# A change to a kernel

A Trainium2 kernel in raw Bass. Each change is traced through the code before it is run; then its result is given, and at the end why.

## The inputs

From the reference program:

~~~python
D_MODEL = 1024
BATCH = 1
SEQ = 512
DEPTH = 1
CHUNK = 64
CONV_CH = 512
CONV_WIDTH = 31
N_HEADS = 8
HEAD_DIM = 64
N_KV = 2
ATTN_W = N_HEADS * HEAD_DIM
IDX_HEADS = 8
IDX_DIM = 32
TOPK_MAX = 256
Q_BLOCK = 128
REL_BUCKETS = 32
REL_MAX_DIST = 128
N_GROUPS = 4
EXPERTS_PER_GROUP = 8
N_EXPERTS = N_GROUPS * EXPERTS_PER_GROUP
EXPERT_FF = 256
TOP_IN_GROUP = 2
EPS = 1e-6
SPLITS = (2 * CONV_CH, ATTN_W, N_KV * HEAD_DIM, N_KV * HEAD_DIM,
          IDX_HEADS * IDX_DIM, IDX_DIM, IDX_HEADS, D_MODEL, D_MODEL)
IN_COLS = 2 * CONV_CH + ATTN_W + 2 * N_KV * HEAD_DIM + IDX_HEADS * IDX_DIM + IDX_DIM + IDX_HEADS + 2 * D_MODEL
kernel_name = "hybrid_conv_dsa_hmoe_block"
_drawn_inputs = setup_inputs
def setup_inputs(seed: int = 0) -> dict:
    key = jax.random.key(seed)
    ks = jax.random.split(key, 24)
    nrm = lambda k, shape, scale: jax.random.normal(k, shape, jnp.float32) * scale
    D = D_MODEL
    return {
        "x": nrm(ks[0], (BATCH, SEQ, D), 1.0),
        "g_mix": 1.0 + nrm(ks[1], (DEPTH, D), 0.01),
        "w_in": nrm(ks[2], (DEPTH, D, IN_COLS), D ** -0.5),
        "conv_w": nrm(ks[3], (DEPTH, CONV_WIDTH, CONV_CH), CONV_WIDTH ** -0.5),
        "conv_b": nrm(ks[4], (DEPTH, CONV_CH), 0.01),
        "conv_ln_g": 1.0 + nrm(ks[5], (DEPTH, CONV_CH), 0.01),
        "conv_ln_b": nrm(ks[6], (DEPTH, CONV_CH), 0.01),
        "w_conv_out": nrm(ks[7], (DEPTH, CONV_CH, D), CONV_CH ** -0.5),
        "w_attn_out": nrm(ks[8], (DEPTH, ATTN_W, D), ATTN_W ** -0.5),
        "w_out": nrm(ks[9], (DEPTH, D, D), D ** -0.5),
        "rel_bias": nrm(ks[10], (REL_BUCKETS, N_HEADS), 0.5),
        "g_ffn": 1.0 + nrm(ks[11], (DEPTH, D), 0.01),
        "w_group_router": nrm(ks[12], (DEPTH, D, N_GROUPS), D ** -0.5),
        "b_group_router": nrm(ks[13], (DEPTH, N_GROUPS), 0.01),
        "w_expert_router": nrm(ks[14], (DEPTH, N_GROUPS, D, EXPERTS_PER_GROUP), D ** -0.5),
        "b_expert_router": nrm(ks[15], (DEPTH, N_GROUPS, EXPERTS_PER_GROUP), 0.01),
        "w_e_gate": nrm(ks[16], (DEPTH, N_EXPERTS, D, EXPERT_FF), D ** -0.5),
        "w_e_up": nrm(ks[17], (DEPTH, N_EXPERTS, D, EXPERT_FF), D ** -0.5),
        "w_e_down": nrm(ks[18], (DEPTH, N_EXPERTS, EXPERT_FF, D), EXPERT_FF ** -0.5),
        "g_final": 1.0 + nrm(ks[19], (D,), 0.01),
    }
def setup_inputs(seed=0):
    import zlib
    import numpy as np
    out = dict(_drawn_inputs(seed))
    spreads = {}
    factors = {'conv_ln_g': 16.42,
     'conv_ln_b': 15.753,
     'b_group_router': 23.119,
     'b_expert_router': 15.564,
     'g_final': 32.144,
     'g_mix': 3.13,
     'conv_b': 2.685,
     'g_ffn': 5.189}
    for name, (base, spread) in spreads.items():
        noise = np.random.default_rng([zlib.crc32(name.encode()), seed]).standard_normal(out[name].shape)
        drawn = base * np.exp(spread * noise) if base else spread * noise
        out[name] = __import__('jax').numpy.asarray(drawn.astype(out[name].dtype))
    for name, factor in factors.items():
        out[name] = (out[name] * factor).astype(out[name].dtype)
    return out
~~~

## The kernel

This version passes the check below. Parts that the changes do not touch are left out, as marked.

~~~python
from contextlib import ExitStack
import numpy as np
import concourse.bass as bass
from concourse import mybir
F32 = mybir.dt.float32
BF16 = mybir.dt.bfloat16
F32R = mybir.dt.float32r
I32 = mybir.dt.int32
U32 = mybir.dt.uint32
ALU = mybir.AluOpType
ACT = mybir.ActivationFunctionType
AX = mybir.AxisListType.X
P = 128
BANK = 512
# ... lines 15 to 20 left out
BIG_ROW = 4096
# ... lines 22 to 31 left out
def spread(ap, axis, n):
    shape = list(ap.shape)
    shape.insert(axis, n)
    return ap.unsqueeze(axis).to_broadcast(shape)
def build(nc, x, g_mix, w_in, conv_w, conv_b, conv_ln_g, conv_ln_b, w_conv_out, w_attn_out, w_out,
          rel_bias, g_ffn, w_gr, b_gr, w_er, b_er, w_e_gate, w_e_up, w_e_down, g_final, out):
    _, T, D = x.shape
    TB = T // P
    KD = D // P
    C = conv_w.shape[2]
    CC = C // P
    TAPS = conv_w.shape[1]
    PAD = TAPS - 1
    H = rel_bias.shape[1]
# ... lines 46 to 55 stand in the diff
    QI0 = 2 * C + H * HEAD_DIM + 2 * P
    KI0 = QI0 + IH * ID
    GATE0 = KI0 + ID + IH
# ... lines 59 to 64 stand in the diff
            return ctx.enter_context(nc.sbuf_tensor(name, shape, dt))
        def sem(name):
            return ctx.enter_context(nc.semaphore(name))
        bank = [ctx.enter_context(nc.psum_tensor(f"bank{i}", [P, BANK], F32)) for i in range(8)]
# ... lines 69 to 73 left out
        region = [r0, r1]
        win = [r0[:, s * 2048:(s + 1) * 2048].rearrange("p (k n) -> p k n", k=KD) for s in range(2)]
        relu = r0[:, 4096:8192].rearrange("p (u n) -> p u n", u=8)
        prob = [r0[:, 4096 + s * 2048:6144 + s * 2048].rearrange("p (r n) -> p r n", r=4) for s in range(2)]
        wao = r0[:, 0:4096].rearrange("p (k n) -> p k n", k=CC)
        wco = r0[:, 8192:12288].rearrange("p (k n) -> p k n", k=CC)
# ... lines 80 to 86 stand in the diff
        gates_at = nc.sbuf_base - 4 * 2 * KD * T
        gA, gB = gates[:, 0:KD, :], gates[:, KD:2 * KD, :]
        h2row = gates[:, 0:KD, :].rearrange("p k n -> p (k n)").rearrange("p (b n) -> p b n", b=TB)
        def part(name, shape, at_):
            return nc.alloc_sbuf_tensor_at(name, shape, F32R, offset=at_).ap()
        h_hi = part("h_hi", [P, KD, T], r0_at + 4 * 8192)
        h_lo = part("h_lo", [P, KD, T], r1_at + 4 * 4096)
        w_part = part("w_part", [P, 2, 2, 1024], r1_at + 4 * 8192)
        qi_part = part("qi_part", [P, 2, 2, T], gates_at)
        ki_part = part("ki_part", [P, 2, T], gates_at + 4 * 2048)
        o_part = part("o_part", [P, 2, CC, T], r0_at + 4 * 4096)
        s_part = part("s_part", [P, 2, CC, T], r1_at + 4 * 4096)
# ... lines 99 to 115 stand in the diff
        qT = sb("qT", [P, CC, T])
        oT = qT[:, :, :]
        g_bc = qT[:, :, :].rearrange("p k n -> p (k n)").rearrange("p (u n) -> p u n", u=2)
        kT = sb("kT", [P, 2, T])
        vrow = sb("v_rows", [P, TB, P])
        glu = sb("glu", [P, CC, PAD + T])
        bm = sb("bm", [P, 4, T])
        score, work = bm[:, 2, :], bm[:, 3, :]
        vT, wiT = bm[:, 1, :], bm[0:IH, 0, :]
        mask = sb("mask", [P, 1280])
        MOFF = [0, 128, 384, 768]
        ident = sb("ident", [P, P])
# ... lines 128 to 137 stand in the diff
        cv = sb("cv", [P, CC, TAPS + 3])
        gmix = gflat[:, 4096:5120]
        relbT = sb("relbT", [H, 32])
        gdist = sb("gdist", [H, 640])
        wsm = gflat[:, 5120:5120 + KD * NSMALL].rearrange("p (k n) -> p k n", k=KD)
# ... lines 143 to 156 left out
        def piece(words):
            cut[0] += words
            return gluf[:, cut[0] - words:cut[0]]
# ... lines 160 to 166 left out
        Mtot = mask[:, 896:912].bitcast(BF16)
        big = piece(4 * TB * NE).rearrange("p (u c b e) -> p u c b e", u=2, c=2, b=TB)
        cnt = sb("cnt", [P, NE])
        cnti = sb("cnti", [P, NE], I32)
        nseg = sb("nseg", [P, PAIRS])
        tend = sb("tend", [P, PAIRS])
        hib = sb("hib", [P, NE])
        tab = sb("tab", [P, PAIRS + 1], I32)
        posc = sb("posc", [P, 2 * TB])
        hic = sb("hic", [P, 2 * TB])
        posi = sb("posi", [P, 2 * TB], I32)
# ... lines 178 to 186 stand in the diff
        toki = sb("toki", [P, MAXT], I32)
        sidx = sb("sidx", [P, MAXT], U32)
        gidx = sb("gidx", [P, MAXT + RING + 1], U32)
        carrier = sb("carrier", [P, 6])
        gi1 = sb("gi1", [P, RING], U32)
        si1 = sb("si1", [P, RING], U32)
# ... lines 193 to 209 left out
        gathered = [sem(f"gathered{u}") for u in range(RING)]
        scattered = [sem(f"scattered{u}") for u in range(RING)]
        ld_y = [sem(f"ld_y{b}") for b in range(TB)]
        st_out = sem("st_out")
        names = """consts_ready ss_done var_ready rstd_ready h_ready cv_mm cv_ev xt_mm hhi_ready hlo_ready
            g_ready w_hi w_lo unit_mm unit_ev index_lo glu_done conv_step vt_mm vt_ev ix_mm ix_relu ix_acc
            mask_ready conv_ready ln_mm yc_ready sq_ready lnvar_ready lnstd_ready z_ready silu_ready s_hi s_lo
            bm_ready qk_mm lg_done nm_ready ex_done ri_ready p_ready pt_mm pt_ev pv_mm ot_ev o_hi o_lo gate_ready branch_ev
            merged m_hi m_lo wo_mm wo_ev h2_ready x2_mm x2_ev wr_ready
            rt_mm exp_in exp_out m_ready rank_mm oh_ready tab_mm tab_ready gu_half gu_mm silu_g hid_ready
            hidT_mm hidT_ev y_mm yev_a yev_v xg_mm xtev_a xtev_v idx_copy y_add o_scaled o_half o_ready dve_chain pool_chain
            ys_free rows_ready xg_ready sidx_copy""".split()
        S = {n: sem(n) for n in names}
        block = ctx.enter_context(nc.Block())
        pair_col = [c * P for c in (14, 12, 8, 10, 0, 2, 4, 6)] + [GATE0 + D + 2 * P * i for i in range(4)] \
            + [GATE0 + 2 * P * i for i in range(4)]
# ... lines 226 to 231 left out
        def unit_raw(u):
# ... lines 233 to 240 left out
            hf, kp = divmod(u - WO0, 4)
            return wout[hf][:, 2 * kp:2 * kp + 2, :]
        def unit_part(u, part_):
            raw = unit_raw(u)
            k, n = raw.shape[1], raw.shape[2]
            if u >= WO1:
# ... lines 247 to 252 stand in the diff
        for i in range(len(attn)):
            units_a.append(nxt)
# ... lines 255 to 260 left out
        def wo_bank(hf, b):
            return 2 + b if hf else (6, 7, 0, 1)[b]
        w_in2 = w_in[0].rearrange("(p k) n -> p k n", k=KD)
        @block.sync
        def _(sp):
# ... lines 266 to 268 left out
            for p in range(len(pair_col)):
# ... lines 270 to 272 left out
                if p == 1:
# ... lines 274 to 280 left out
                    sp.dma_start(br[:, 0:NG], b_gr.to_broadcast([P, NG])).then_inc(ld_router, 16)
                    sp.dma_start(br[:, NG:LW], b_er.rearrange("a g e -> a (g e)").to_broadcast([P, NE]))\
                        .then_inc(ld_router, 16)
                if p == 3:
                    sp.wait_ge(S["g_ready"], 1)
                    sp.dma_start(bias_dram, spread(gdist[:], 1, P)).then_inc(st_bias, 16)
# ... lines 287 to 296 left out
            for hf, before_ in ((0, CO0), (1, WO0)):
                sp.wait_ge(S["w_lo"], before_)
                sp.dma_start(wout[hf], wo_in[:, :, hf * BANK:(hf + 1) * BANK]).then_inc(ld_wout[hf], 16)
            sp.wait_ge(S["o_lo"], CC)
            sp.dma_start(g_bc[:, 0, :], g_ffn.to_broadcast([P, D])).then_inc(ld_gbc, 16)
# ... lines 302 to 344 stand in the diff
            for b in range(TB):
                if b == 2:
                    sp.wait_ge(S["xtev_a"], tiles + 1)
                    sp.wait_ge(S["xtev_v"], tiles + 1)
                for c in range(2):
                    sp.dma_start(yrow[:, 2 * ((b + 2) % TB) + c, :], y_dram[c * T + b * P:c * T + (b + 1) * P, :])\
                        .then_inc(ld_y[b], 16)
            for b in range(TB):
                sp.wait_ge(S["o_ready"], b + 1)
                if b < TB - 1:
                    sp.wait_ge(S["o_half"], b + 1)
# ... lines 356 to 358 left out
        def _(pool):
            g = nc.gpsimd
            done = [0]
            def link(ins):
                done[0] += 1
                ins.then_inc(S["pool_chain"], 1)
                pool.wait_ge(S["pool_chain"], done[0])
            for name in ("hid_ready", "hidT_mm", "hidT_ev", "yev_a", "yev_v") + ("ys_free",) * RING:
                pool.sem_inc(S[name], 1)
            g.memset(mhalf[:], -0.5)
            link(g.memset(ident[:], 0.0))
            link(g.affine_select(out=ident[:], in_=ident[:], compare_op=ALU.not_equal, fill=1.0, base=0,
                                 pattern=[[-1, P]], channel_multiplier=1))
# ... lines 372 to 377 left out
            for b in range(TB):
                pool.wait_ge(S["var_ready"], b + 1)
                g.tensor_tensor(rs[:, 0, b:b + 1], ss[:, 0, b:b + 1], mhalf[:], ALU.pow)\
# ... lines 381 to 392 stand in the diff
            def split_lo(u):
                pool.wait_ge(S["w_hi"], u + 1)
                g.tensor_tensor(unit_part(u, 1), unit_raw(u), unit_part(u, 0).bitcast(F32), ALU.subtract)\
                    .then_inc(S["w_lo"], 1)
            def bias_mask(i):
# ... lines 398 to 405 left out
                for r in range(4):
                    g.tensor_tensor(bm[:, r, 0:n], bias[:, 4 * gr + r, T - n:T], mask[:, MOFF[b]:MOFF[b] + n],
                                    ALU.add).then_inc(S["bm_ready"], 1)
# ... lines 409 to 427 left out
            pool.wait_ge(S["tab_ready"], 1)
            def hold(n, free=None):
# ... lines 430 to 437 stand in the diff
                g.tensor_copy(gi1[:, u:u + 1], gidx[:, bass.ds(t, 1)] if not isinstance(t, int) else gidx[:, t:t + 1])\
# ... lines 439 to 445 stand in the diff
            gather(1, 1)
            pool.wait_ge(gathered[0], 16)
# ... lines 448 to 453 left out
            gather(RING, 0)
            with pool.Fori(0, MAXT // RING) as i:
                for q in range(RING):
                    t = RING * i + q
                    with pool.If(t < tiles):
# ... lines 459 to 463 left out
                        gather(t + (RING + 1), (q + 1) % RING)
                        if q == RING - 1:
                            pool.wait_ge(scattered[0], 16 * i + 16)
                            hold(2, S["ys_free"])
                        else:
                            with pool.If(i > 0):
                                pool.wait_ge(scattered[q + 1], 16 * i)
                                hold(2, S["ys_free"])
                        hold(1)
                        g.tensor_copy(si1[:, q:q + 1], sidx[:, bass.ds(t, 1)]).then_inc(S["sidx_copy"], 1)
                        pool.wait_ge(S["sidx_copy"], t + 1)
# ... lines 475 to 481 stand in the diff
            for b in range(TB):
                pool.wait_ge(S["var_ready"], 2 * TB + b + 1)
                g.tensor_tensor(rs[:, 2, b:b + 1], ss[:, 2, b:b + 1], mhalf[:], ALU.pow)\
                    .then_inc(S["rstd_ready"], 1)
                if b:
                    pool.wait_ge(S["o_scaled"], b)
                    g.tensor_tensor(xr[:, b - 1, BANK:D], xr[:, b - 1, BANK:D], g_bc[:, 1, BANK:D], ALU.mult)\
                        .then_inc(S["o_half"], 1)
        @block.tensor
        def _(pe):
            mm = nc.tensor.matmul
            tr = nc.tensor.transpose
            pe.wait_ge(S["consts_ready"], 1)
            def transpose_rows(rows, ready, mm_sem, ev_sem, banks, after=None):
                for b in range(TB):
                    pe.wait_ge(ready, b + 1)
                    view = rows[:, b, :].rearrange("p (q k) -> p k q", k=KD)
# ... lines 499 to 528 left out
            def index_products(group):
                b, hb = 1 + group // 2, group % 2
                n = P * (b + 1)
                for i in range(4):
# ... lines 533 to 535 left out
                    rows = slice(32 * i, 32 * i + 32)
                    products(bank[2 + i][:, 0:n], [qi_part[rows, p, hb, b * P:(b + 1) * P] for p in range(2)],
                             [ki_part[rows, p, 0:n] for p in range(2)], True, True).then_inc(S["ix_mm"], 1)
# ... lines 539 to 663 left out
            mm(bank[2][:, 0:TB * NE], before[:], flat(Mb), start=True, stop=False)
            mm(bank[2][:, 0:TB * NE], ones_b[:], flat(Mpre), start=False, stop=True)
# ... lines 666 to 682 stand in the diff
                for slot in range(2):
                    first = pe.value_load(tab[0:1, bass.ds(2 * i + slot, 1)], min_val=0, max_val=MAXT - 1)
                    end = pe.value_load(tab[0:1, bass.ds(2 * i + (slot + 1), 1)], min_val=1, max_val=MAXT - 1)
                    with pe.Fori(first, end) as t:
                        pe.wait_ge(ld_gu[slot], 128 * i + 128)
# ... lines 688 to 718 stand in the diff
            act.dma_start(gmix, g_mix.to_broadcast([P, D])).then_inc(ld_gmix, 16)
            def split_hi(u):
# ... lines 721 to 735 left out
                a(unit_part(u, 0), unit_raw(u), ACT.Copy).then_inc(S["w_hi"], 1)
# ... lines 737 to 777 left out
            for n in range(2 * TB):
# ... lines 779 to 782 left out
                b, kh = n // 2, n % 2
                a(h_hi[:, 4 * kh:4 * kh + 4, b * P:(b + 1) * P],
                  bank[4 + n % 4][:].rearrange("p (k n) -> p k n", k=4), ACT.Copy).then_inc(S["hhi_ready"], 1)
# ... lines 786 to 789 left out
            a(wi[:, :, :].rearrange("p b h -> p (b h)"), bank[7][:, 0:TB * IH], ACT.Copy,
              scale=float(ID * IH) ** -0.5).then_inc(S["vt_ev"], 1)
# ... lines 792 to 799 left out
            a(vrow[:, :, :].rearrange("p b n -> p (b n)"), bank[6][:], ACT.Copy).then_inc(S["vt_ev"], 1)
# ... lines 801 to 836 left out
            for c in range(CC):
                a(o_part[:, 0, c, :], oT[:, c, :], ACT.Copy).then_inc(S["o_hi"], 1)
# ... lines 839 to 852 left out
            for c in range(CC):
                act.wait_ge(S["silu_ready"], c + 1)
                a(s_part[:, 0, c, :], sT[:, c, :], ACT.Copy).then_inc(S["s_hi"], 1)
# ... lines 856 to 863 left out
            for n in range(KD):
# ... lines 865 to 867 left out
                a(m_hi[:, n, :], gA[:, n, :], ACT.Copy).then_inc(S["m_hi"], 1)
# ... lines 869 to 875 left out
            for n in range(2 * TB):
                act.wait_ge(S["x2_mm"], n + 1)
                b, kh = n // 2, n % 2
                a(h2T[:, 4 * kh:4 * kh + 4, b * P:(b + 1) * P],
                  bank[6 + n % 2][:].rearrange("p (k n) -> p k n", k=4), ACT.Copy).then_inc(S["x2_ev"], 1)
            act.wait_ge(S["exp_in"], 1)
            a(gw[:, 1, :, 0:NG], gw[:, 0, :, 0:NG], ACT.Exp).then_inc(S["exp_out"], 1)
            act.wait_ge(S["exp_in"], 2)
# ... lines 884 to 901 stand in the diff
                  accum_out=ss[:, 2, b:b + 1]).then_inc(S["ss_done"], 1)
                if b:
                    act.wait_ge(S["rstd_ready"], 2 * TB + b)
                    a(xr[:, b - 1, BANK:D], xr[:, b - 1, BANK:D], ACT.Copy, scale=rs[:, 2, b - 1:b])\
                        .then_inc(S["o_scaled"], 1)
        @block.vector
        def _(dve):
            v = nc.vector
            done = [0]
            def link(ins):
                done[0] += 1
                ins.then_inc(S["dve_chain"], 1)
                dve.wait_ge(S["dve_chain"], done[0])
# ... lines 915 to 919 left out
            def h_low(n):
                dve.wait_ge(S["hhi_ready"], n + 1)
                b, kh = n // 2, n % 2
                at_ = (slice(None), slice(4 * kh, 4 * kh + 4), slice(b * P, (b + 1) * P))
                v.tensor_tensor(h_lo[at_], bank[4 + n % 4][:].rearrange("p (k n) -> p k n", k=4),
                                h_hi[at_].bitcast(F32), ALU.subtract).then_inc(S["hlo_ready"], 1)
# ... lines 926 to 981 left out
            TURNS = (TAPS - 1) // TAPU
            turns_done = [0]
            def conv_piece(turns):
                pair, first = divmod(turns_done[0], TURNS)
                turns_done[0] += turns
                blocks = (2 * pair, 2 * pair + 1)
                base = pair * 2 * TAPS
                if first == 0:
                    for c in blocks:
                        v.tensor_scalar(yv[:, c, :], glu[:, c, 0:T], cv[:, c, 0:1], cv[:, c, TAPS:TAPS + 1],
                                        ALU.mult, ALU.add).then_inc(S["conv_step"], 1)
                with dve.Fori(0, turns) as i:
                    for u in range(TAPU):
                        for c in blocks:
                            dve.wait_ge(S["conv_step"], i * (2 * TAPU)
                                        + (base + first * 2 * TAPU + 2 * u + (c - blocks[0]) + 1))
                            v.scalar_tensor_tensor(yv[:, c, :], glu[:, c, bass.ds(i * TAPU + (first * TAPU + u + 1), T)],
                                                   cv[:, c, bass.ds(i * TAPU + (first * TAPU + u + 1), 1)],
                                                   yv[:, c, :], ALU.mult, ALU.add).then_inc(S["conv_step"], 1)
            def logits_out(i):
# ... lines 1002 to 1011 left out
                v.tensor_scalar(nm[:, i % 2, :], mx[:, i % 2, :], -1.0, None, ALU.mult).then_inc(S["nm_ready"], 1)
# ... lines 1013 to 1044 left out
            v.tensor_scalar(score, bank[7][:], 1.0 / C, EPS, ALU.mult, ALU.add).then_inc(S["lnvar_ready"], 1)
# ... lines 1046 to 1051 left out
            for c in range(CC):
                v.tensor_tensor(yv[:, c, :], yv[:, c, :], work, ALU.mult).then_inc(S["z_ready"], 1)
# ... lines 1054 to 1065 left out
            for n in range(KD):
# ... lines 1067 to 1071 left out
                v.tensor_tensor(gA[:, n, :], gA[:, n, :], gB[:, n, :], ALU.add).then_inc(S["merged"], 1)
# ... lines 1073 to 1081 left out
            def residual(hf, b):
                v.tensor_tensor(xr[:, b, hf * BANK:(hf + 1) * BANK], xr[:, b, hf * BANK:(hf + 1) * BANK],
                                bank[wo_bank(hf, b)][:], ALU.add).then_inc(S["wo_ev"], 1)
# ... lines 1085 to 1087 left out
            for b in range(TB):
# ... lines 1089 to 1092 left out
                v.scalar_tensor_tensor(h2row[:, b, :], xr[:, b, :], rs[:, 1, b:b + 1], g_bc[:, 0, :],
                                       ALU.mult, ALU.mult).then_inc(S["h2_ready"], 1)
# ... lines 1095 to 1112 left out
            first_max(gw[:, 8, :, :], gw[:, 9, :, :], gs[:, 3, :], gw[:, 10, :, :], gw[:, 11, :, :], EG)
            v.tensor_tensor(gs[:, 7, :], gs[:, 3, :], gs[:, 2, :], ALU.subtract).then_inc(S["exp_in"], 1)
            for c, one in enumerate((gw[:, 7, :, :], gw[:, 11, :, :])):
                last = v.tensor_tensor(Mf[:, c, :, :].rearrange("p b (g e) -> p b g e", g=NG),
                                       spread(oneg, 3, EG), spread(one, 2, NG), ALU.mult)
            link(last)
            link(v.tensor_tensor(Mb, Mf[:, 0, :, :], Mf[:, 1, :, :], ALU.add))
            link(v.memset(Mpre[:, 0, :], 0.0))
            for b in range(1, TB):
                link(v.tensor_tensor(Mpre[:, b, :], Mpre[:, b - 1, :], Mb[:, b - 1, :], ALU.add))
# ... lines 1123 to 1139 stand in the diff
                last = v.tensor_tensor(big[:, 1, c, :, :], Mf[:, c, :, :], spread(hib[:], 1, TB), ALU.mult)
            link(last)
            v.tensor_reduce(hic[:], big[:, 1, :, :, :].rearrange("p c b e -> p (c b) e"), AX, ALU.add)
# ... lines 1143 to 1165 stand in the diff
            link(v.tensor_tensor(gs[:, 6, :], gs[:, 4, :], gs[:, 5, :], ALU.mult))
# ... lines 1167 to 1174 stand in the diff
            v.tensor_copy(xg, ring[:, 0, :]).then_inc(S["xg_ready"], 1)
            rows_T(0)
            with dve.Fori(0, tiles) as t:
                dve.wait_ge(S["rows_ready"], t + 2)
# ... lines 1179 to 1192 stand in the diff
                    for c in range(2):
                        if b and c:
                            mean_square(2, b - 1)
                        v.scalar_tensor_tensor(xr[:, b, :], yrow[:, 2 * ((b + 2) % TB) + c, :], wts[:, c, b:b + 1],
                                               xr[:, b, :], ALU.mult, ALU.add).then_inc(S["y_add"], 1)
                        dve.wait_ge(S["y_add"], 2 * b + c + 1)
                if b == TB:
                    mean_square(2, b - 1)
                if b:
                    dve.wait_ge(S["rstd_ready"], 2 * TB + b)
                    n = BANK if b < TB else D
                    v.scalar_tensor_tensor(xr[:, b - 1, 0:n], xr[:, b - 1, 0:n], rs[:, 2, b - 1:b], g_bc[:, 1, 0:n],
                                           ALU.mult, ALU.mult).then_inc(S["o_ready"], 1)
# ... lines 1206 to 1222 left out
~~~

## The check

Each version is built for the chip and then run in the instruction-level simulator with its race detector on. The run must end, and the outputs must be finite and agree with the reference within bounds. A version can fail by a data race, a semaphore race, a deadlock, NaN or inf, wrong values, a read of memory that it has not written, or a refusal by the build. The simulator fills memory that was never written with NaN and refuses most reads of bytes that still belong to an earlier tile.

## Change 1, to the kernel above

~~~diff
--- before.py
+++ after.py
@@ -46,10 +46,10 @@
     NG, EG = w_er.shape[1], w_er.shape[3]
     NE = NG * EG
     FF = w_e_gate.shape[3]
-    SLOTS = 64
+    SLOTS = 32
     PAIRS = NE // 2
     RING = 4
-    MAXT = 32
+    MAXT = 48
     assert PAIRS + (2 * T - PAIRS) // SLOTS < MAXT
     IH, ID = 8, 32
     LW = NG + NE
@@ -59,6 +59,8 @@
     NSMALL = ID + IH
     h2_dram = nc.dram_tensor("h2_rows", (T, D), F32).ap()
     y_dram = nc.dram_tensor("expert_rows", (2 * T, D), F32).ap()
+    h2_halves = h2_dram.rearrange("t (u n) -> (t u) n", u=2)
+    y_halves = y_dram.rearrange("t (u n) -> (t u) n", u=2)
     bias_dram = nc.dram_tensor("bias_by_distance", (H, P, 640), F32).ap()
     with ExitStack() as ctx:
         def sb(name, shape, dt=F32):
@@ -80,7 +82,7 @@
         wout = [r0[:, o:o + 4096].rearrange("p (k n) -> p k n", k=KD) for o in (0, 8192)]
         hrow = r1[:, 0:4096].rearrange("p (b n) -> p b n", b=TB)
         bias = r1[:, 0:4096].rearrange("p (h n) -> p h n", h=H)
-        w_gu = [r[:, 0:8192].rearrange("p (e m k f) -> p e m k f", e=2, m=2, k=KD) for r in region]
+        w_gu = [r[:, 0:8192].rearrange("p (e m u k f) -> p e m u k f", e=2, m=2, u=2, k=KD // 2) for r in region]
         w_dn = [r[:, 8192:12288].rearrange("p (e j n) -> p e j n", e=2, j=2) for r in region]
         xr = sb("x_rows", [P, TB, D])
         gates = sb("gates", [P, 2 * KD, T])
@@ -99,17 +101,17 @@
         m_hi = part("m_hi", [P, KD, T], gates_at + 4 * 4096)
         m_lo = part("m_lo", [P, KD, T], r1_at)
         gflat = gates[:, :, :].rearrange("p k n -> p (k n)")
-        xg = gflat[:, 0:1024]
-        xTs = gflat[:, 1024:2048].rearrange("p (k n) -> p k n", k=KD)
-        hid = gflat[:, 2048:2304]
-        sil = gflat[:, 2304:2560]
-        hidT = gflat[:, 2560:2816].rearrange("p (j n) -> p j n", j=2)
-        ring = gflat[:, 4096:8192].rearrange("p (u n) -> p u n", u=RING)
+        xg = gflat[:, 0:BANK]
+        xTs = gflat[:, 1024:1024 + BANK].rearrange("p (k n) -> p k n", k=KD // 2)
+        hid = gflat[:, 2048:2048 + P]
+        sil = gflat[:, 2304:2304 + P]
+        hidT = gflat[:, 2560:2560 + P]
+        ring = gflat[:, 4096:4096 + RING * BANK].rearrange("p (u n) -> p u n", u=RING)
         yrow = gflat.rearrange("p (u n) -> p u n", u=8)
         conv_buf = sb("conv_buf", [P, 2 * CC, T])
         yv, sT = conv_buf[:, 0:CC, :], conv_buf[:, CC:2 * CC, :]
         h2T = conv_buf
-        ys = conv_buf[:, :, :].rearrange("p (u k) n -> p u (k n)", u=RING)
+        ys = conv_buf[:, 0:RING, :]
         pT = sT.rearrange("p s (r n) -> p s r n", r=4)
         sig = yv
         index_score = sT[:, 0, :]
@@ -128,10 +130,11 @@
         ones = sb("ones", [P, P])
         ones_b = sb("ones_b", [P, P], BF16)
         before = sb("before", [P, P], BF16)
-        iota64 = sb("iota64", [P, 64])
+        iota = sb("iota", [P, 2 * MAXT])
+        part_half = sb("part_half", [P, 1])
         part1 = sb("part1", [P, 1])
         blkcode = sb("blkcode", [P, 2 * TB])
-        half32 = sb("half32", [P, NE])
+        half_tiles = sb("half_tiles", [P, NE])
         rev = sb("rev", [P, EG])
         mhalf = sb("mhalf", [P, 1])
         cvrow = gflat[0:TAPS + 3, 5504:5504 + C]
@@ -178,9 +181,10 @@
         loi = sb("loi", [P, 2 * TB], I32)
         segi = sb("segi", [P, 2 * TB], I32)
         hi = sb("hi", [P, 2 * TB])
-        ohhi = piece(2 * TB * 64).rearrange("p (c n) -> p c n", c=2 * TB)
-        ohlo = mask[:, 0:256].bitcast(BF16).rearrange("p (c n) -> p c n", c=2 * TB)
-        ohv = mask[:, 256:768].bitcast(BF16).rearrange("p (c u n) -> p c u n", c=2 * TB, u=2)
+        bmf = bm[:, :, :].rearrange("p u n -> p (u n)")
+        ohhi = bmf[:, 0:768].rearrange("p (c n) -> p c n", c=2 * TB)
+        ohlo = mask[:, 0:128].bitcast(BF16).rearrange("p (c n) -> p c n", c=2 * TB)
+        ohv = bmf[:, 768:1536].bitcast(BF16).rearrange("p (c u n) -> p c u n", c=2 * TB, u=2)
         inv = sb("inv", [P, MAXT])
         dst = sb("dst", [P, MAXT])
         dsti = sb("dsti", [P, MAXT], I32)
@@ -247,6 +251,8 @@
                 q, r = divmod(u - WO1, 2)
                 return (o_part, s_part)[q][:, r, 2 * part_:2 * part_ + 2, :]
             return w_part[:, u % 2, part_, 0:k * n].rearrange("p (k n) -> p k n", k=k)
+        def pair_at(s):
+            return (s % NG) * (EG // 2) + s // NG
         attn = [(b, g) for b in range(TB) for g in range(2)]
         tiles_before = [sum(b2 + 1 for b2, _ in attn[:i]) for i in range(len(attn) + 1)]
         units_a, units_b, nxt = [], [], FREE0
@@ -302,43 +308,42 @@
             sp.dma_start(g_bc[:, 1, :], g_final.rearrange("(a n) -> a n", a=1).to_broadcast([P, D]))\
                 .then_inc(ld_gbc, 16)
             def load_expert(slot, pair, e, half):
-                ks = slice(KD // 2 * half, KD // 2 * (half + 1))
+                rows = slice(half * (D // 2), (half + 1) * (D // 2))
                 for m, w in enumerate((w_e_gate, w_e_up)):
-                    sp.dma_start(w_gu[slot][:, e, m, ks, :],
-                                 w[0, bass.ds(pair * 2 + e, 1)].rearrange("a (p k) f -> p (a k) f", k=KD)[:, ks, :])\
+                    sp.dma_start(w_gu[slot][:, e, m, half, :, :],
+                                 w[0, pair * 2 + e, rows, :].rearrange("(p k) f -> p k f", k=KD // 2))\
                         .then_inc(ld_gu[slot], 16)
             def load_half(slot, pair, half):
                 for e in range(2):
                     load_expert(slot, pair, e, half)
             def load_down(slot, pair):
                 for e in range(2):
-                    ex = pair * 2 + e
                     sp.dma_start(w_dn[slot][:, e, :, :],
-                                 w_e_down[0, bass.ds(ex, 1)].rearrange("a (p j) n -> p (a j) n", j=2))\
+                                 w_e_down[0, pair * 2 + e].rearrange("(j p) n -> p j n", j=2))\
                         .then_inc(ld_dn[slot], 16)
             sp.wait_ge(S["w_lo"], NUNIT)
-            load_down(0, 0)
+            load_down(0, pair_at(0))
             for half in range(2):
-                load_expert(0, 0, 0, half)
+                load_expert(0, pair_at(0), 0, half)
             sp.wait_ge(S["wo_mm"], TB)
             for half in range(2):
-                load_expert(0, 0, 1, half)
+                load_expert(0, pair_at(0), 1, half)
             for b in range(TB):
                 sp.wait_ge(S["h2_ready"], b + 1)
                 sp.dma_start(h2_dram[b * P:(b + 1) * P, :], h2row[:, b, :]).then_inc(st_h2, 16)
             for half in range(2):
-                load_half(1, 1, half)
-            load_down(1, 1)
+                load_half(1, pair_at(1), half)
+            load_down(1, pair_at(1))
             sp.wait_ge(S["tab_ready"], 1)
-            with sp.Fori(1, PAIRS // 2) as i:
-                for slot in range(2):
-                    used = sp.value_load(tab[0:1, bass.ds(2 * i - 1 + slot, 1)], min_val=1, max_val=MAXT)
-                    sp.wait_ge(S["gu_half"], used)
-                    load_half(slot, 2 * i + slot, 0)
-                    sp.wait_ge(S["gu_mm"], used)
-                    load_half(slot, 2 * i + slot, 1)
-                    sp.wait_ge(S["y_mm"], 2 * used)
-                    load_down(slot, 2 * i + slot)
+            for n in range(2, PAIRS):
+                slot, pair = n % 2, pair_at(n)
+                used = sp.value_load(tab[0:1, n - 1:n], min_val=1, max_val=MAXT)
+                sp.wait_ge(S["gu_half"], used)
+                load_half(slot, pair, 0)
+                sp.wait_ge(S["gu_mm"], used)
+                load_half(slot, pair, 1)
+                sp.wait_ge(S["y_mm"], used)
+                load_down(slot, pair)
             tiles = sp.value_load(tab[0:1, PAIRS:PAIRS + 1], min_val=PAIRS, max_val=MAXT - 1)
             for n in range(RING):
                 sp.wait_ge(scattered[n], ((tiles + (RING - 1 - n)) // RING) * 16)
@@ -381,12 +386,15 @@
                     .then_inc(S["rstd_ready"], 1)
             g.affine_select(out=before[:], in_=ones_b[:], compare_op=ALU.is_gt, fill=0.0, base=0,
                             pattern=[[1, P]], channel_multiplier=-1)
-            g.iota(iota64[:], pattern=[[1, 64]], base=0, channel_multiplier=0, allow_small_or_imprecise_dtypes=True)
+            g.iota(iota[:], pattern=[[1, 2 * MAXT]], base=0, channel_multiplier=0, allow_small_or_imprecise_dtypes=True)
             g.iota(part1[:], pattern=[[1, 1]], base=1, channel_multiplier=1, allow_small_or_imprecise_dtypes=True)
             g.iota(blkcode[:], pattern=[[T, 2], [P, TB]], base=0, channel_multiplier=0,
                    allow_small_or_imprecise_dtypes=True)
-            g.iota(half32[:], pattern=[[0, PAIRS], [32, 2]], base=0, channel_multiplier=0,
+            g.iota(half_tiles[:], pattern=[[0, PAIRS], [MAXT, 2]], base=0, channel_multiplier=0,
                    allow_small_or_imprecise_dtypes=True)
+            link(g.memset(part_half[:], 0.0))
+            for c in (1, 3):
+                link(g.memset(part_half[32 * c:32 * c + 32, :], 1.0))
             g.iota(rev[:], pattern=[[-1, EG]], base=EG, channel_multiplier=0, allow_small_or_imprecise_dtypes=True)
             link(g.memset(mask[:, 0:P], 0.0))
             g.memset(mask[0:CHUNK, CHUNK:P], MASKED).then_inc(S["consts_ready"], 1)
@@ -430,8 +438,8 @@
                 ins = g.tensor_tensor(carrier[:, n:n + 1], mhalf[:], mhalf[:], ALU.add)
                 if free is not None:
                     ins.then_inc(free, 1)
-            last_token = pool.to_reg(T - 1)
-            last_row = pool.to_reg(2 * T - 1)
+            last_token = pool.to_reg(2 * T - 1)
+            last_row = pool.to_reg(4 * T - 1)
             tiles = pool.value_load(tab[0:1, PAIRS:PAIRS + 1], min_val=PAIRS, max_val=MAXT - 1)
             pool.wait_ge(S["tab_ready"], 2)
             def gather(t, u):
@@ -439,7 +447,7 @@
                     .then_inc(S["idx_copy"], 1)
                 pool.wait_ge(S["idx_copy"], t + 1)
                 hold(0)
-                g.indirect_dma_start(out=ring[:, u, :], out_offset=None, in_=h2_dram,
+                g.indirect_dma_start(out=ring[:, u, :], out_offset=None, in_=h2_halves,
                                      in_offset=bass.IndirectOffsetOnAxis(ap=gi1[:, u:u + 1], axis=0),
                                      bounds_check=last_token, oob_is_err=False).then_inc(gathered[u], 16)
             gather(0, 0)
@@ -475,7 +483,7 @@
                         pool.wait_ge(S["yev_a"], t + 2)
                         pool.wait_ge(S["yev_v"], t + 2)
                         hold(5)
-                        g.indirect_dma_start(out=y_dram,
+                        g.indirect_dma_start(out=y_halves,
                                              out_offset=bass.IndirectOffsetOnAxis(ap=si1[:, q:q + 1], axis=0),
                                              in_=ys[:, q, :], in_offset=None,
                                              bounds_check=last_row, oob_is_err=False).then_inc(scattered[q], 16)
@@ -666,17 +674,17 @@
             mm(bank[3][:, 0:NE], ones_b[:], Mtot, start=True, stop=True).then_inc(S["rank_mm"], 1)
             pe.wait_ge(S["oh_ready"], 1)
             for cc in range(2 * TB):
-                for hf in range(2):
-                    last = mm(bank[4][64 * hf:64 * hf + 64, 0:2 * MAXT], ohlo[:, cc, :],
-                              ohv[:, cc, :, hf * MAXT:(hf + 1) * MAXT], start=(cc == 0), stop=(cc == 2 * TB - 1))
+                for c in range(4):
+                    last = mm(bank[4][32 * c:32 * c + 32, 0:2 * MAXT], ohlo[:, cc, :],
+                              ohv[:, cc, :, c // 2 * MAXT:(c // 2 + 1) * MAXT], start=(cc == 0),
+                              stop=(cc == 2 * TB - 1))
             last.then_inc(S["tab_mm"], 1)
             def transpose_tile(t):
                 pe.wait_ge(S["xg_ready"], t + 1)
-                view = xg.rearrange("p (q k) -> p k q", k=KD)
-                for kh in range(2):
-                    for kk in range(4):
-                        last = tr(bank[6 + kh][:, kk * P:(kk + 1) * P], view[:, 4 * kh + kk, :], ident[:])
-                    last.then_inc(S["xg_mm"], 1)
+                view = xg.rearrange("p (q k) -> p k q", k=KD // 2)
+                for k in range(KD // 2):
+                    last = tr(bank[6][:, k * P:(k + 1) * P], view[:, k, :], ident[:])
+                last.then_inc(S["xg_mm"], 1)
             pe.wait_ge(S["x2_ev"], 2 * TB)
             transpose_tile(0)
             with pe.Fori(0, PAIRS // 2) as i:
@@ -688,31 +696,33 @@
                         pe.wait_ge(S["xtev_a"], t + 1)
                         pe.wait_ge(S["xtev_v"], t + 1)
                         pe.wait_ge(S["hid_ready"], t + 1)
-                        for k in range(KD):
-                            for e in range(2):
-                                last = mm(bank[0][64 * e:64 * e + 64, :], xTs[:, k, 64 * e:64 * e + 64],
-                                          w_gu[slot][:, e, :, k, :], start=(k == 0), stop=(k == KD - 1))
-                            if k == KD // 2 - 1:
+                        for half in range(2):
+                            for k in range(KD // 2):
+                                for c in range(4):
+                                    e, j = divmod(c, 2)
+                                    at_ = 64 * e + 32 * half
+                                    last = mm(bank[0][32 * c:32 * c + 32, 0:FF], xTs[:, k, at_:at_ + 32],
+                                              w_gu[slot][:, e, :, half, k, j * P:(j + 1) * P],
+                                              start=(half == 0 and k == 0), stop=(half == 1 and k == KD // 2 - 1))
+                            if half == 0:
                                 last.then_inc(S["gu_half"], 1)
                         last.then_inc(S["gu_mm"], 1)
                         transpose_tile(t + 1)
                         pe.wait_ge(S["hid_ready"], t + 2)
                         pe.wait_ge(S["hidT_ev"], t + 1)
-                        view = hid.rearrange("p (q j) -> p j q", j=2)
-                        for j in range(2):
-                            last = tr(bank[1][:, j * P:(j + 1) * P], view[:, j, :], ident[:])
-                        last.then_inc(S["hidT_mm"], 1)
+                        tr(bank[1][:, 0:P], hid, ident[:]).then_inc(S["hidT_mm"], 1)
                         pe.wait_ge(S["hidT_ev"], t + 2)
                         pe.wait_ge(S["yev_a"], t + 1)
                         pe.wait_ge(S["yev_v"], t + 1)
                         pe.wait_ge(ld_dn[slot], 32 * i + 32)
-                        for n in range(2):
-                            for j in range(2):
-                                for e in range(2):
-                                    last = mm(bank[2 + n][64 * e:64 * e + 64, :], hidT[:, j, 64 * e:64 * e + 64],
-                                              w_dn[slot][:, e, j, n * BANK:(n + 1) * BANK],
-                                              start=(j == 0), stop=(j == 1))
-                            last.then_inc(S["y_mm"], 1)
+                        for j in range(2):
+                            for c in range(4):
+                                e, n = divmod(c, 2)
+                                at_ = 64 * e + 32 * j
+                                last = mm(bank[2][32 * c:32 * c + 32, :], hidT[:, at_:at_ + 32],
+                                          w_dn[slot][:, e, j, n * BANK:(n + 1) * BANK],
+                                          start=(j == 0), stop=(j == 1))
+                        last.then_inc(S["y_mm"], 1)
         @block.scalar
         def _(act):
             a = nc.scalar.activation
@@ -884,18 +894,18 @@
             a(gs[:, 8, :], gs[:, 7, :], ACT.Exp).then_inc(S["exp_out"], 1)
             act.wait_ge(S["tab_ready"], 1)
             def rows_T(t):
-                act.wait_ge(S["xg_mm"], 2 * t + 1)
-                a(xTs[:, 0:4, :].rearrange("p k n -> p (k n)"), bank[6][:], ACT.Copy).then_inc(S["xtev_a"], 1)
+                act.wait_ge(S["xg_mm"], t + 1)
+                a(xTs[:, 0:2, :].rearrange("p k n -> p (k n)"), bank[6][:, 0:2 * P], ACT.Copy).then_inc(S["xtev_a"], 1)
             tiles = act.value_load(tab[0:1, PAIRS:PAIRS + 1], min_val=PAIRS, max_val=MAXT - 1)
             rows_T(0)
             with act.Fori(0, tiles) as t:
                 act.wait_ge(S["gu_mm"], t + 1)
                 act.wait_ge(S["hid_ready"], t + 1)
-                a(sil, bank[0][:, 0:FF], ACT.Silu).then_inc(S["silu_g"], 1)
+                a(sil, bank[0][:, 0:P], ACT.Silu).then_inc(S["silu_g"], 1)
                 rows_T(t + 1)
-                act.wait_ge(S["y_mm"], 2 * t + 2)
+                act.wait_ge(S["y_mm"], t + 1)
                 act.wait_ge(S["ys_free"], t + 1)
-                a(ys[:, t % RING, BANK:2 * BANK], bank[3][:], ACT.Copy).then_inc(S["yev_a"], 1)
+                a(ys[:, t % RING, BANK // 2:BANK], bank[2][:, BANK // 2:BANK], ACT.Copy).then_inc(S["yev_a"], 1)
             for b in range(TB):
                 act.wait_ge(S["y_add"], 2 * b + 2)
                 a(conv_buf[:, 2 * b:2 * b + 2, :].rearrange("p k n -> p (k n)"), xr[:, b, :], ACT.Square,
@@ -1123,17 +1133,20 @@
             v.tensor_tensor(Mtot, Mpre[:, TB - 1, :], Mb[:, TB - 1, :], ALU.add).then_inc(S["m_ready"], 1)
             dve.wait_ge(S["rank_mm"], 1)
             link(v.tensor_scalar(cnti[:], bank[3][:, 0:NE], float(SLOTS - 1), None, ALU.add))
-            link(v.tensor_scalar(cnti[:], cnti[:], 6, None, ALU.arith_shift_right))
+            link(v.tensor_scalar(cnti[:], cnti[:], 5, None, ALU.arith_shift_right))
             link(v.tensor_copy(cnt[:], cnti[:]))
-            pairs = cnt[:].rearrange("p (q e) -> p q e", e=2)
-            link(v.tensor_reduce(nseg[:], pairs, AX, ALU.max))
+            pairs = cnt[:].rearrange("p (g q e) -> p q g e", g=NG, e=2)
+            link(v.tensor_reduce(nseg[:].rearrange("p (q g) -> p q g", g=NG), pairs, AX, ALU.max))
             link(v.tensor_scalar(nseg[:], nseg[:], 1.0, None, ALU.max))
             v.memset(tab[:, 0:1], 0)
             link(v.tensor_tensor_scan(tend[:], ones[:, 0:PAIRS], nseg[:], 0.0, ALU.mult, ALU.add))
             v.tensor_copy(tab[:, 1:PAIRS + 1], tend[:]).then_inc(S["tab_ready"], 1)
             link(v.tensor_tensor(nseg[:], tend[:], nseg[:], ALU.subtract))
-            link(v.tensor_tensor(hib[:].rearrange("p (q e) -> p q e", e=2), spread(nseg[:], 2, 2),
-                                 half32[:].rearrange("p (q e) -> p q e", e=2), ALU.add))
+            starts = nseg[:].rearrange("p (q g) -> p g q", g=NG)
+            for e in range(2):
+                last = v.tensor_tensor(hib[:].rearrange("p (g q e) -> p g q e", g=NG, e=2)[:, :, :, e], starts,
+                                       half_tiles[:].rearrange("p (g q e) -> p g q e", g=NG, e=2)[:, :, :, e], ALU.add)
+            link(last)
             ranks = bank[2][:, 0:TB * NE].rearrange("p (b e) -> p b e", b=TB)
             for c in range(2):
                 v.tensor_tensor(big[:, 0, c, :, :], Mf[:, c, :, :], ranks, ALU.mult)
@@ -1143,23 +1156,25 @@
             link(v.tensor_reduce(posc[:], big[:, 0, :, :, :].rearrange("p c b e -> p (c b) e"), AX, ALU.add))
             link(v.tensor_copy(posi[:], posc[:]))
             v.tensor_scalar(loi[:], posi[:], SLOTS - 1, None, ALU.bitwise_and)
-            link(v.tensor_scalar(segi[:], posi[:], 6, None, ALU.arith_shift_right))
+            link(v.tensor_scalar(segi[:], posi[:], 5, None, ALU.arith_shift_right))
             v.tensor_tensor(hi[:], segi[:], hic[:], ALU.add)
             link(v.tensor_copy(posc[:], loi[:]))
-            v.tensor_tensor(ohlo, spread(iota64[:], 1, 2 * TB), spread(posc[:], 2, 64), ALU.is_equal)
-            link(v.tensor_tensor(ohhi, spread(iota64[:], 1, 2 * TB), spread(hi[:], 2, 64), ALU.is_equal))
+            v.tensor_tensor(ohlo, spread(iota[:, 0:SLOTS], 1, 2 * TB), spread(posc[:], 2, SLOTS), ALU.is_equal)
+            link(v.tensor_tensor(ohhi, spread(iota[:], 1, 2 * TB), spread(hi[:], 2, 2 * MAXT), ALU.is_equal))
             v.tensor_scalar(ohv[:, :, 0, :], ohhi, part1[:], None, ALU.mult)
-            v.tensor_tensor(ohv[:, :, 1, :], ohhi, spread(blkcode[:], 2, 64), ALU.mult).then_inc(S["oh_ready"], 1)
+            v.tensor_tensor(ohv[:, :, 1, :], ohhi, spread(blkcode[:], 2, 2 * MAXT), ALU.mult).then_inc(S["oh_ready"], 1)
             v.memset(gidx[:, MAXT:MAXT + RING + 1], BIG_ROW)
             dve.wait_ge(S["tab_mm"], 1)
             v.tensor_copy(dst[:], bank[4][:, MAXT:2 * MAXT])
-            link(v.tensor_scalar(inv[:], bank[4][:, 0:MAXT], 0.0, float(BIG_ROW), ALU.is_equal, ALU.mult))
+            v.tensor_scalar(inv[:], bank[4][:, 0:MAXT], 0.0, float(BIG_ROW), ALU.is_equal, ALU.mult)
             link(v.scalar_tensor_tensor(dst[:], bank[4][:, 0:MAXT], -1.0, dst[:],
                                         ALU.add, ALU.add))
+            v.tensor_scalar(inv[:], inv[:], part_half[:], None, ALU.add)
             link(v.tensor_scalar(dsti[:], dst[:], 0.0, None, ALU.max))
             link(v.tensor_scalar(toki[:], dsti[:], T - 1, None, ALU.bitwise_and))
-            v.tensor_tensor(sidx[:], dsti[:], inv[:], ALU.add)
-            v.tensor_tensor(gidx[:, 0:MAXT], toki[:], inv[:], ALU.add).then_inc(S["tab_ready"], 1)
+            v.scalar_tensor_tensor(sidx[:], dsti[:], 2.0, inv[:], ALU.mult, ALU.add)
+            v.scalar_tensor_tensor(gidx[:, 0:MAXT], toki[:], 2.0, inv[:], ALU.mult, ALU.add)\
+                .then_inc(S["tab_ready"], 1)
             dve.wait_ge(S["exp_out"], 2)
             link(v.tensor_reduce(gs[:, 4, :], gw[:, 1, :, 0:NG], AX, ALU.add))
             link(v.tensor_scalar(gs[:, 5, :], gs[:, 8, :], 1.0, None, ALU.add))
@@ -1167,8 +1182,9 @@
             link(v.reciprocal(wts[:, 0, :], gs[:, 6, :]))
             link(v.tensor_tensor(wts[:, 1, :], wts[:, 0, :], gs[:, 8, :], ALU.mult))
             def rows_T(t):
-                dve.wait_ge(S["xg_mm"], 2 * t + 2)
-                v.tensor_copy(xTs[:, 4:8, :].rearrange("p k n -> p (k n)"), bank[7][:]).then_inc(S["xtev_v"], 1)
+                dve.wait_ge(S["xg_mm"], t + 1)
+                v.tensor_copy(xTs[:, 2:4, :].rearrange("p k n -> p (k n)"), bank[6][:, 2 * P:4 * P])\
+                    .then_inc(S["xtev_v"], 1)
             dve.wait_ge(S["tab_ready"], 2)
             tiles = dve.value_load(tab[0:1, PAIRS:PAIRS + 1], min_val=PAIRS, max_val=MAXT - 1)
             dve.wait_ge(S["rows_ready"], 1)
@@ -1179,14 +1195,13 @@
                 v.tensor_copy(xg, ring[:, (t + 1) % RING, :]).then_inc(S["xg_ready"], 1)
                 dve.wait_ge(S["silu_g"], t + 1)
                 dve.wait_ge(S["hidT_mm"], t + 1)
-                v.tensor_tensor(hid, sil, bank[0][:, FF:2 * FF], ALU.mult).then_inc(S["hid_ready"], 1)
+                v.tensor_tensor(hid, sil, bank[0][:, P:2 * P], ALU.mult).then_inc(S["hid_ready"], 1)
                 rows_T(t + 1)
                 dve.wait_ge(S["hidT_mm"], t + 2)
-                v.tensor_copy(hidT[:, :, :].rearrange("p j n -> p (j n)"), bank[1][:, 0:2 * P])\
-                    .then_inc(S["hidT_ev"], 1)
-                dve.wait_ge(S["y_mm"], 2 * t + 1)
+                v.tensor_copy(hidT, bank[1][:, 0:P]).then_inc(S["hidT_ev"], 1)
+                dve.wait_ge(S["y_mm"], t + 1)
                 dve.wait_ge(S["ys_free"], t + 1)
-                v.tensor_copy(ys[:, t % RING, 0:BANK], bank[2][:]).then_inc(S["yev_v"], 1)
+                v.tensor_copy(ys[:, t % RING, 0:BANK // 2], bank[2][:, 0:BANK // 2]).then_inc(S["yev_v"], 1)
             for b in range(TB + 1):
                 if b < TB:
                     dve.wait_ge(ld_y[b], 32)
~~~

### Trace

1. Hunks in order.
   - Constants: SLOTS 64→32, MAXT 32→48.
   - `h2_halves`, `y_halves`: half-row views of the two DRAM tensors.
   - `w_gu` gains a half axis `u`. `xg`, `xTs`, `hid`, `sil`, `hidT`, `ring` and `ys` shrink.
   - `iota` is 96 wide; `part_half` is new; `half_tiles` replaces `half32`.
   - `ohhi` and `ohv` move to `bm`; `ohlo` shrinks in `mask`.
   - `pair_at` reorders pairs; the SP loop is unrolled and `y_mm` counts one per tile.
   - Pool: new constants, bounds and DRAM views.
   - PE: four 32-column tiles on banks 4, 0 and 2; transposes only on bank 6.
   - ACT and DVE: evacuations of banks 6 and 2 are split between the two engines.
   - DVE table: shift 5, permuted pairs, `part_half` added, one `link` dropped.

2. Tile count. The assert gives 16 + (1024−16)//32 = 16 + 31 = 47 < 48. The sum over pairs of max(1, ceil(c/32)) is at most 16 + 1008/32 = 47.5, so 47. `gidx` has 48+5 columns and the prefetch reaches index at most 47+4 = 51. Closed.

3. Pair order. `nseg` is indexed q·4+g from counts laid out (g q e). `pair_at(s)` = (s%4)·4 + s//4 returns g·4+q. `starts` reads "(q g) → g q" and lands in `hib` as (g q e). For s=5, g=1 and q=1, so the pair is 5; for s=1, pair 4. Weights and starts agree. Closed.

4. Tables. `hi` lies in 0..95 and `iota` has 96 entries. `ohhi` takes 8·96 = 768 words; `ohv` takes 8·2·96 = 1536 bf16, which is 768 words; both fit the 2048 words of `bm`. `ohlo` takes 8·32 = 256 bf16 = 128 words. Group c of bank 4 takes `c // 2 * MAXT`, so c=0,1 give expert 0 and c=2,3 expert 1. Columns 0:48 hold the token code and 48:96 the block code, as DVE reads them. Block codes are multiples of 128 up to 896 and the others are at most 128, all exact in bf16. The earlier users of `bm` that are printed (bias, score, work, vT, wiT) finish before the merge. Some buffer definitions are left out and are not guessed at.

5. Half rows. Groups 1 and 3 have `part_half` 1, so a valid slot gets 2·token+half and 2·row+half. An invalid slot gets dst −1, clamped to 0, plus 4096 or 4097, above both bounds 1023 and 2047. The unfetched ring rows lie in `gates` words 4096:6144, which `gB` and `m_hi` wrote earlier, so they hold old finite data. Both memsets of `part_half` are linked before `consts_ready`. Closed.

6. Expert algebra. The transpose puts feature 512·half+4p+k of column 64e+32·half+slot on partition p. The weight load uses the same `(p k)` within `rows`. Bank 0 quadrant c=2e+j gets 256 columns, gate then up for FF half j, and start occurs only at half 0, k 0. `hid` is then [128,128], and its transpose has column 64e+32j+slot. `w_dn` with `(j p)` matches. Bank 2 quadrant c=2e+n gets output half n, matching the scatter. Each quadrant has its own accumulation group, and the Trainium skill's PSUM page states groups in different quadrants of a bank are independent. Column start 96 is a legal tile position.

7. Tile-loop counts. Trip t=0: PE waits `xtev_a`,`xtev_v` ≥ 1 and `hid_ready` ≥ 1 (primed), then gives `gu_mm` 1, `xg_mm` 2, `hidT_mm` 2 (primed) and `y_mm` 2 (primed once? the preset list names no `y_mm`, so it is 1). ACT and DVE wait `y_mm` ≥ t+1 = 1, consistent. Middle t=20: `y_mm` ≥ 21 after 21 tiles. Last t=46: 47. SP at n=2 reads tab[1], the end of slot 0, and waits `y_mm` ≥ that end. At n=15 it reads tab[14], the end of slot 13. The loads give 8·16 = 128 per pair on `ld_gu` and 32 on `ld_dn`, matching PE's waits. No deadlock.

8. Bank 6. ACT runs `bank[6][:, 0:2 * P]` after `xg_mm` ≥ t+1, and DVE runs `bank[6][:, 2 * P:4 * P]` after the same `xg_mm` ≥ t+1. Does anything order them? ACT increments `xtev_a` and DVE `xtev_v`; neither engine waits on the other's count. Both cover all four quadrants of one bank. The same holds for bank 2, where ACT takes columns 256:512 and DVE 0:256, both after `y_mm` ≥ t+1. Before, the pairs were banks 6/7 and 2/3. The PSUM page names ACT-read against DVE-read on one bank × quadrant as a collision even with disjoint columns. This is open on any overlapping schedule, and follows as a bank conflict.

9. The dropped `link`. The new order is
   `v.tensor_copy(dst[:], bank[4][:, MAXT:2 * MAXT])`,
   `v.tensor_scalar(inv[:], bank[4][:, 0:MAXT], ...)`,
   `link(v.scalar_tensor_tensor(dst[:], bank[4][:, 0:MAXT], -1.0, dst[:], ...))`.
   What orders the copy's write of `dst` before the third instruction's read? Formerly `link` on `inv` waited on `dve_chain` between them, and its completion covered the earlier copy. Now no wait stands there; the next wait comes after the reader. Is queue order enough? The VectorE page says a same-engine read-after-write is not made safe by the drain. It also measured that one intervening op removes the stale read on silicon, so values may come out right. An ordering by semaphore is nevertheless missing. The kernel's `conv_piece` shows the discipline: it waits on `conv_step` for the same block's previous step even though the other block's instruction sits between. This read of `dst` has no such wait on any schedule.

10. Remaining links. `inv` is written, then the linked `dst` completes, then `inv` plus `part_half` is written, then the linked `dsti` and `toki` complete before `sidx` and `gidx` read it. Sound. The new `hib` loop links its last write; sound.

11. Weighing. Indexing, algebra, space and counts close. The unguarded `dst` read comes first and is present on every schedule. The ACT/DVE conflict on bank 6, then bank 2, follows when the tiles start. Both are unordered accesses to the same memory. The doubt is whether the detector accepts one intervening DVE instruction and two readers of one bank. The forecast is a data race at `dst`.

Verdict before the run: it fails with a data race (chance of passing: 14 in 100).

### Result

The version failed with a data race.

~~~text
RaceCondition: Single-core race (core 0)
READ(dst) without proper synchronization with prior op WRITE(dst) which is DVE instruction #531, but this READ is only synchronized with DVE instructions through #529.
Prior Instruction I-5282 : DVE TensorCopy wait:S[tab_mm]>=1 out=[dt.float32@dst_set:[[48, 128], [1, 48]]] in=[dt.float32@bank4_set+48:[[512, 128], [1, 48]]] 
Current Instruction I-5284 : DVE TensorScalarPtr out=[dt.float32@dst_set:[[48, 128], [1, 48]]] in=[dt.float32@bank4_set:[[512, 128], [1, 48]], -1, dt.float32@dst_set:[[48, 128], [1, 48]]] op0=AluOpType.add reverse0=False op1=AluOpType.add reverse1=False apply_transpose=False is_tensor_scalar_addr=False is_scalar_tensor_tensor=True is_tensor_tensor_scan=False negate_second_output=False  update:S[dve_chain]++1
~~~

## Trying a fix

Step 9 found it: I-5282, DVE #531, writes `dst`; I-5284 reads it, synchronized only through #529. The dropped `link` on `inv` must return between them. Step 8's unordered ACT and DVE reads of banks 6 and 2 also need order, supplied by waiting on ACT's counts.

~~~diff
--- before.py
+++ after.py
@@ -1167,5 +1167,5 @@
             dve.wait_ge(S["tab_mm"], 1)
             v.tensor_copy(dst[:], bank[4][:, MAXT:2 * MAXT])
-            v.tensor_scalar(inv[:], bank[4][:, 0:MAXT], 0.0, float(BIG_ROW), ALU.is_equal, ALU.mult)
+            link(v.tensor_scalar(inv[:], bank[4][:, 0:MAXT], 0.0, float(BIG_ROW), ALU.is_equal, ALU.mult))
             link(v.scalar_tensor_tensor(dst[:], bank[4][:, 0:MAXT], -1.0, dst[:],
                                         ALU.add, ALU.add))
@@ -1183,5 +1183,5 @@
             link(v.tensor_tensor(wts[:, 1, :], wts[:, 0, :], gs[:, 8, :], ALU.mult))
             def rows_T(t):
-                dve.wait_ge(S["xg_mm"], t + 1)
+                dve.wait_ge(S["xtev_a"], t + 1)
                 v.tensor_copy(xTs[:, 2:4, :].rearrange("p k n -> p (k n)"), bank[6][:, 2 * P:4 * P])\
                     .then_inc(S["xtev_v"], 1)
@@ -1200,5 +1200,5 @@
                 dve.wait_ge(S["hidT_mm"], t + 2)
                 v.tensor_copy(hidT, bank[1][:, 0:P]).then_inc(S["hidT_ev"], 1)
-                dve.wait_ge(S["y_mm"], t + 1)
+                dve.wait_ge(S["yev_a"], t + 2)
                 dve.wait_ge(S["ys_free"], t + 1)
                 v.tensor_copy(ys[:, t % RING, 0:BANK // 2], bank[2][:, 0:BANK // 2]).then_inc(S["yev_v"], 1)
~~~

The restored `link` completes the copy and `inv` before `dst` is read. ACT waits for the matmuls, so `xtev_a` and `yev_a` order PE and ACT before DVE; `yev_a` starts at 1, hence t + 2. ACT's evacuation of a tile needs nothing from DVE's evacuation of that tile, so no cycle forms. The remaining risk is a later fault, in the tile loop or the values, that the early stop hid; a pass is more likely. Chance of passing: 77 in 100.

The patched version passed the check.

The run confirms the patched version under the check (it was not run on a chip). No run tested the `link` and the two changed waits apart, so neither wait is proven needed for the check. The patch cures the fault and gives up the overlap of the bank 6 and bank 2 evacuations. "must return" is too strong: `link` on the copy would also do. "needs nothing" holds per bank: ACT's bank 2 copy needs `xtev_v`.

## Why change 1 failed

The deciding rule comes from the message: program order on DVE does not synchronize a read with an earlier DVE write.

On a chip, the VectorE page says the drain does not make such a read safe, yet measured one intervening DVE op removing the stale read, for two other access shapes; harm is unclear (not run).

The trace in hindsight. Step 9 decided it.

Step 5 is false in "Both memsets of `part_half`": there are three, one of 0.0 and two from `for c in (1, 3)`; all are linked, so its finding stands.

Step 1 is false in "transposes only on bank 6": that holds for `transpose_tile`, while `tr(bank[1][:, 0:P], hid, ident[:])` writes bank 1; no later step rests on it.

Step 4 noted left-out buffer definitions without resting on them.

The first result settles that one intervening DVE instruction does not satisfy the check. Whether the check would report step 8's sharing is not settled: the failing run stopped earlier, and the patched version puts ACT's read before DVE's on bank 6 and bank 2. By the PSUM page the two reads must be ordered on a chip, one way or the other.

To carry over. When an edit removes a completion wait between DVE instructions, check every earlier write that the wait also covered, not just the output of the instruction that carried it; here the `link` on `inv` was also the ordering for `dst`.
